# Re-interleaving the late gate projections with the decode sliding-window attention on TensorE

A Trainium2 kernel in raw Bass, reviewed for correctness before it was run.

## The reference

~~~python
import jax, jax.numpy as jnp
from jax import lax
import numpy as np
D_MODEL = 1024
BATCH = 1
SEQ = 256
DEPTH = 1
DEC_BATCH = 8
DEC_SEQ = 1
PAST_LEN = 2048
PAGE_SIZE = 128
BRANCH_W = D_MODEL // 2
SWA_HEAD_DIM = 64
SWA_HEADS = BRANCH_W // SWA_HEAD_DIM
SWA_KV_HEADS = 2
WINDOW = 128
SWA_BLOCK = 128
GDN_HEAD_DIM = 128
GDN_HEADS = BRANCH_W // GDN_HEAD_DIM
CONV_WIDTH = 4
GDN_CHUNK = 64
MEM_LEN = 256
MEM_HEADS = 4
MEM_HEAD_DIM = BRANCH_W // MEM_HEADS
N_BRANCH = 3
N_EXPERTS = 32
TOP_K = 4
D_FF = D_MODEL
SWIGLU_LIMIT = 7.0
SWIGLU_ALPHA = 1.702
MOE_BLOCK = 128
EPS = 1e-6
SWA_Q_W = SWA_HEADS * SWA_HEAD_DIM
SWA_KV_W = SWA_KV_HEADS * SWA_HEAD_DIM
GDN_W = GDN_HEADS * GDN_HEAD_DIM
GDN_CONV_W = 3 * GDN_W
MEM_W = MEM_HEADS * MEM_HEAD_DIM
GATE_W = N_BRANCH * D_MODEL
IN_SPLITS = (SWA_Q_W, SWA_KV_W, SWA_KV_W, GDN_W, GDN_W, GDN_W, GDN_W, GDN_HEADS, GDN_HEADS, MEM_W, GATE_W)
IN_WIDTH = sum(IN_SPLITS)
IN_OFFSETS = tuple(int(o) for o in np.cumsum(IN_SPLITS)[:-1])
kernel_name = 'hybrid_swa_gdn_mem_moe_step'
F32 = jnp.float32
def rms_norm(x, gain):
    xf = x.astype(F32)
    y = xf * lax.rsqrt(jnp.mean(xf * xf, axis=-1, keepdims=True) + EPS) * gain.astype(F32)
    return y.astype(x.dtype)
def l2_norm(x):
    xf = x.astype(F32)
    return xf * lax.rsqrt(jnp.sum(xf * xf, axis=-1, keepdims=True) + EPS)
def alibi_slopes(n):
    return jnp.asarray(2.0 ** (-8.0 * np.arange(1, n + 1) / n), F32)
def sliding_window_attention(q, k_all, v_all, pos0, sinks):
    B, L, H, Dh = q.shape
    KVH = k_all.shape[2]
    G = H // KVH
    QB = SWA_BLOCK if L % SWA_BLOCK == 0 else L
    NB = L // QB
    KS = QB + WINDOW
    idx = np.arange(NB)[:, None] * QB + np.arange(KS)[None, :]
    kb = k_all[:, idx]
    vb = v_all[:, idx]
    qb = q.reshape(B, NB, QB, KVH, G, Dh)
    q_pos = pos0 + np.arange(L).reshape(NB, QB)
    k_pos = pos0 - WINDOW + idx
    dist = q_pos[:, :, None] - k_pos[:, None, :]
    valid = (dist >= 0) & (dist <= WINDOW) & (k_pos[:, None, :] >= 0)
    slopes = alibi_slopes(H).reshape(KVH, G)
    s = jnp.einsum('bnqkgd,bnskd->bnkgqs', qb, kb).astype(F32) * (Dh ** -0.5)
    s = s - slopes[None, None, :, :, None, None] * dist.astype(np.float32)[None, :, None, None, :, :]
    s = jnp.where(valid[None, :, None, None, :, :], s, -jnp.inf)
    sink = jnp.broadcast_to(sinks.astype(F32).reshape(1, 1, KVH, G, 1, 1), s.shape[:-1] + (1,))
    p = jax.nn.softmax(jnp.concatenate([s, sink], axis=-1), axis=-1)[..., :-1]
    o = jnp.einsum('bnkgqs,bnskd->bnqkgd', p.astype(vb.dtype), vb)
    return o.reshape(B, L, H * Dh)
def causal_conv_silu(x, prev, w):
    L = x.shape[1]
    xp = jnp.concatenate([prev.astype(x.dtype), x], axis=1)
    y = xp[:, 0:L] * w[0]
    for j in range(1, CONV_WIDTH):
        y = y + xp[:, j:j + L] * w[j]
    return jax.nn.silu(y), xp[:, -(CONV_WIDTH - 1):]
def _to_chunks(a, n, c):
    b, h = a.shape[0], a.shape[2]
    a = a.reshape((b, n, c, h) + a.shape[3:])
    return jnp.swapaxes(jnp.swapaxes(a, 0, 1), 2, 3)
def gated_delta_rule(q, k, v, g, beta, s0):
    B, L, H, DK = q.shape
    DV = v.shape[-1]
    C = GDN_CHUNK
    pad = (-L) % C
    n = (L + pad) // C
    def prep(a):
        a = a.astype(F32)
        a = jnp.pad(a, [(0, 0), (0, pad)] + [(0, 0)] * (a.ndim - 2))
        return _to_chunks(a, n, C)
    qc = prep(q) * (DK ** -0.5)
    kc, vc, gc, bc = prep(k), prep(v), prep(g), prep(beta)
    gcum = jnp.cumsum(gc, axis=-1)
    incl = np.tril(np.ones((C, C), bool))
    strict = np.tril(np.ones((C, C), bool), -1)
    gdiff = gcum[..., :, None] - gcum[..., None, :]
    decay = jnp.where(incl, jnp.exp(jnp.where(incl, gdiff, 0.0)), 0.0)
    kb = kc * bc[..., None]
    a_mat = jnp.where(strict, jnp.einsum('nbhik,nbhjk->nbhij', kb, kc) * decay, 0.0)
    eye = jnp.eye(C, dtype=F32)
    t_mat = lax.linalg.triangular_solve(eye + a_mat, jnp.broadcast_to(eye, a_mat.shape),
                                        left_side=True, lower=True, unit_diagonal=True)
    u = jnp.einsum('nbhij,nbhjv->nbhiv', t_mat, vc * bc[..., None])
    w = jnp.einsum('nbhij,nbhjk->nbhik', t_mat, kb * jnp.exp(gcum)[..., None])
    intra = jnp.where(incl, jnp.einsum('nbhik,nbhjk->nbhij', qc, kc) * decay, 0.0)
    def step(s, inp):
        q_i, k_i, u_i, w_i, g_i, a_i = inp
        v_new = u_i - jnp.einsum('bhck,bhkv->bhcv', w_i, s)
        o = (jnp.einsum('bhck,bhkv->bhcv', q_i * jnp.exp(g_i)[..., None], s)
             + jnp.einsum('bhij,bhjv->bhiv', a_i, v_new))
        g_last = g_i[..., -1:]
        s = (s * jnp.exp(g_last)[..., None]
             + jnp.einsum('bhck,bhcv->bhkv', k_i * jnp.exp(g_last - g_i)[..., None], v_new))
        return s, o
    s_fin, o = lax.scan(step, s0.astype(F32), (qc, kc, u, w, gcum, intra))
    o = jnp.transpose(o, (1, 0, 3, 2, 4)).reshape(B, n * C, H, DV)[:, :L]
    return o, s_fin
def memory_kv(mem, mem_norm, w_mem_kv, k_norm_mem):
    B, M, _ = mem.shape
    kv = rms_norm(mem, mem_norm) @ w_mem_kv
    k, v = jnp.split(kv, 2, axis=-1)
    k = rms_norm(k.reshape(B, M, MEM_HEADS, MEM_HEAD_DIM), k_norm_mem)
    return k, v.reshape(B, M, MEM_HEADS, MEM_HEAD_DIM)
def memory_attention(q, mem_k, mem_v):
    s = jnp.einsum('blhd,bmhd->bhlm', q, mem_k.astype(q.dtype)).astype(F32) * (q.shape[-1] ** -0.5)
    p = jax.nn.softmax(s, axis=-1)
    o = jnp.einsum('bhlm,bmhd->blhd', p.astype(q.dtype), mem_v.astype(q.dtype))
    return o.reshape(q.shape[0], q.shape[1], -1)
def moe_ffn(x2, w_router, b_router, w_mlp1, b_mlp1, w_mlp2, b_mlp2):
    T, D = x2.shape
    logits = x2.astype(F32) @ w_router.astype(F32) + b_router.astype(F32)
    top_val, top_idx = lax.top_k(logits, TOP_K)
    gate = jax.nn.softmax(top_val, axis=-1)
    n_rows = T * TOP_K
    flat_e = top_idx.reshape(-1).astype(jnp.int32)
    flat_tok = jnp.repeat(jnp.arange(T, dtype=jnp.int32), TOP_K)
    flat_g = gate.reshape(-1)
    order = jnp.argsort(flat_e)
    se, stok, sg = flat_e[order], flat_tok[order], flat_g[order]
    counts = jax.ops.segment_sum(jnp.ones((n_rows,), jnp.int32), flat_e, num_segments=N_EXPERTS)
    starts = jnp.cumsum(counts) - counts
    padded = (counts + MOE_BLOCK - 1) // MOE_BLOCK * MOE_BLOCK
    pends = jnp.cumsum(padded)
    pstarts = pends - padded
    dest = pstarts[se] + jnp.arange(n_rows, dtype=jnp.int32) - starts[se]
    n_blocks = -(-n_rows // MOE_BLOCK) + N_EXPERTS
    n_slots = n_blocks * MOE_BLOCK
    slot_tok = jnp.zeros((n_slots,), jnp.int32).at[dest].set(stok)
    slot_gate = jnp.zeros((n_slots,), F32).at[dest].set(sg)
    block_e = jnp.minimum(jnp.searchsorted(pends, jnp.arange(n_blocks, dtype=jnp.int32) * MOE_BLOCK, side='right'),
                          N_EXPERTS - 1)
    def expert_block(args):
        tok, gb, e = args
        hmid = x2[tok] @ w_mlp1[e] + b_mlp1[e]
        glu = jnp.minimum(hmid[:, :D_FF], SWIGLU_LIMIT)
        lin = jnp.clip(hmid[:, D_FF:], -SWIGLU_LIMIT, SWIGLU_LIMIT)
        act = glu * jax.nn.sigmoid(SWIGLU_ALPHA * glu) * (lin + 1.0)
        y = act @ w_mlp2[e] + b_mlp2[e]
        return y.astype(F32) * gb[:, None]
    ys = lax.map(expert_block, (slot_tok.reshape(n_blocks, MOE_BLOCK), slot_gate.reshape(n_blocks, MOE_BLOCK), block_e))
    out = jnp.zeros((T, D), F32).at[slot_tok].add(ys.reshape(n_slots, D))
    return out.astype(x2.dtype)
def hybrid_layer(x, pos0, win_k, win_v, gdn_state, conv_state, mem_k, mem_v,
                 ln1_gain, w_in, q_norm_swa, k_norm_swa, swa_sinks, conv_w, a_log, dt_bias, gdn_norm,
                 q_norm_mem, w_branch, w_out, ln2_gain, w_router, b_router, w_mlp1, b_mlp1, w_mlp2, b_mlp2):
    B, L, D = x.shape
    h = rms_norm(x, ln1_gain)
    proj = h @ w_in
    (q_s, k_s, v_s, q_g, k_g, v_g, z_g, a_g, b_g, q_m, gate_logits) = jnp.split(proj, IN_OFFSETS, axis=-1)
    q_s = rms_norm(q_s.reshape(B, L, SWA_HEADS, SWA_HEAD_DIM), q_norm_swa)
    k_s = rms_norm(k_s.reshape(B, L, SWA_KV_HEADS, SWA_HEAD_DIM), k_norm_swa)
    v_s = v_s.reshape(B, L, SWA_KV_HEADS, SWA_HEAD_DIM)
    k_all = jnp.concatenate([win_k.astype(k_s.dtype), k_s], axis=1)
    v_all = jnp.concatenate([win_v.astype(v_s.dtype), v_s], axis=1)
    o_swa = sliding_window_attention(q_s, k_all, v_all, pos0, swa_sinks)
    new_win_k, new_win_v = k_all[:, -WINDOW:], v_all[:, -WINDOW:]
    qkv, new_conv = causal_conv_silu(jnp.concatenate([q_g, k_g, v_g], axis=-1), conv_state, conv_w)
    qg, kg, vg = jnp.split(qkv, [GDN_W, 2 * GDN_W], axis=-1)
    qg = l2_norm(qg.reshape(B, L, GDN_HEADS, GDN_HEAD_DIM))
    kg = l2_norm(kg.reshape(B, L, GDN_HEADS, GDN_HEAD_DIM))
    vg = vg.reshape(B, L, GDN_HEADS, GDN_HEAD_DIM)
    beta = jax.nn.sigmoid(b_g.astype(F32))
    g = -jnp.exp(a_log.astype(F32)) * jax.nn.softplus(a_g.astype(F32) + dt_bias.astype(F32))
    o_g, new_s = gated_delta_rule(qg, kg, vg, g, beta, gdn_state)
    o_g = rms_norm(o_g.astype(x.dtype), gdn_norm) * jax.nn.silu(z_g.reshape(B, L, GDN_HEADS, GDN_HEAD_DIM))
    q_m = rms_norm(q_m.reshape(B, L, MEM_HEADS, MEM_HEAD_DIM), q_norm_mem)
    o_m = memory_attention(q_m, mem_k, mem_v)
    branches = jnp.stack([o_swa, o_g.reshape(B, L, GDN_W), o_m], axis=2)
    gates = jax.nn.sigmoid(gate_logits.reshape(B, L, N_BRANCH, D))
    mixed = jnp.einsum('blnc,ncd->blnd', branches, w_branch)
    x = x + jnp.sum(gates * mixed, axis=2) @ w_out
    h2 = rms_norm(x, ln2_gain)
    x = x + moe_ffn(h2.reshape(B * L, D), w_router, b_router, w_mlp1, b_mlp1, w_mlp2, b_mlp2).reshape(B, L, D)
    return x, new_win_k, new_win_v, new_s.astype(gdn_state.dtype), new_conv
def setup_inputs(seed: int = 0) -> dict:
    key = jax.random.key(seed)
    ks = iter(jax.random.split(key, 40))
    def nrm(shape, scale):
        return scale * jax.random.normal(next(ks), shape, F32)
    def gain(shape):
        return 1.0 + nrm(shape, 0.02)
    a_log = jnp.log(jax.random.uniform(next(ks), (DEPTH, GDN_HEADS), F32, 1.0, 16.0))
    dt = jnp.exp(jax.random.uniform(next(ks), (DEPTH, GDN_HEADS), F32, float(np.log(1e-3)), float(np.log(1e-1))))
    dt_bias = dt + jnp.log(-jnp.expm1(-dt))
    return {
        'x_prompt': nrm((BATCH, SEQ, D_MODEL), 1.0),
        'x_sample': nrm((DEC_BATCH, DEC_SEQ, D_MODEL), 1.0),
        'cache_swa_k': nrm((DEPTH, DEC_BATCH, WINDOW, SWA_KV_HEADS, SWA_HEAD_DIM), 1.0),
        'cache_swa_v': nrm((DEPTH, DEC_BATCH, WINDOW, SWA_KV_HEADS, SWA_HEAD_DIM), 1.0),
        'state_gdn': nrm((DEPTH, DEC_BATCH, GDN_HEADS, GDN_HEAD_DIM, GDN_HEAD_DIM), 0.1),
        'state_conv': nrm((DEPTH, DEC_BATCH, CONV_WIDTH - 1, GDN_CONV_W), 1.0),
        'cache_mem_k': nrm((DEPTH, DEC_BATCH, MEM_LEN, MEM_HEADS, MEM_HEAD_DIM), 1.0),
        'cache_mem_v': nrm((DEPTH, DEC_BATCH, MEM_LEN, MEM_HEADS, MEM_HEAD_DIM), 1.0),
        'mem_prompt': nrm((BATCH, MEM_LEN, D_MODEL), 1.0),
        'ln1_gain': gain((DEPTH, D_MODEL)),
        'w_in': nrm((DEPTH, D_MODEL, IN_WIDTH), D_MODEL ** -0.5),
        'q_norm_swa': gain((DEPTH, SWA_HEAD_DIM)),
        'k_norm_swa': gain((DEPTH, SWA_HEAD_DIM)),
        'swa_sinks': nrm((DEPTH, SWA_HEADS), 0.5),
        'conv_w': nrm((DEPTH, CONV_WIDTH, GDN_CONV_W), CONV_WIDTH ** -0.5),
        'a_log': a_log,
        'dt_bias': dt_bias,
        'gdn_norm': gain((DEPTH, GDN_HEAD_DIM)),
        'q_norm_mem': gain((DEPTH, MEM_HEAD_DIM)),
        'k_norm_mem': gain((DEPTH, MEM_HEAD_DIM)),
        'mem_norm': gain((DEPTH, D_MODEL)),
        'w_mem_kv': nrm((DEPTH, D_MODEL, 2 * MEM_W), D_MODEL ** -0.5),
        'w_branch': nrm((DEPTH, N_BRANCH, BRANCH_W, D_MODEL), BRANCH_W ** -0.5),
        'w_out': nrm((DEPTH, D_MODEL, D_MODEL), D_MODEL ** -0.5),
        'ln2_gain': gain((DEPTH, D_MODEL)),
        'w_router': nrm((DEPTH, D_MODEL, N_EXPERTS), D_MODEL ** -0.5),
        'b_router': nrm((DEPTH, N_EXPERTS), 0.01),
        'w_mlp1': nrm((DEPTH, N_EXPERTS, D_MODEL, 2 * D_FF), D_MODEL ** -0.5),
        'b_mlp1': nrm((DEPTH, N_EXPERTS, 2 * D_FF), 0.01),
        'w_mlp2': nrm((DEPTH, N_EXPERTS, D_FF, D_MODEL), D_FF ** -0.5),
        'b_mlp2': nrm((DEPTH, N_EXPERTS, D_MODEL), 0.01),
    }
def reference(x_prompt, x_sample, cache_swa_k, cache_swa_v, state_gdn, state_conv, cache_mem_k, cache_mem_v,
              mem_prompt, ln1_gain, w_in, q_norm_swa, k_norm_swa, swa_sinks, conv_w, a_log, dt_bias, gdn_norm,
              q_norm_mem, k_norm_mem, mem_norm, w_mem_kv, w_branch, w_out, ln2_gain, w_router, b_router,
              w_mlp1, b_mlp1, w_mlp2, b_mlp2):
    xp, xs = x_prompt, x_sample
    Bp = xp.shape[0]
    swa_kp, swa_vp, swa_ks, swa_vs = [], [], [], []
    gdn_p, gdn_s, conv_p, conv_s, mem_kp, mem_vp = [], [], [], [], [], []
    for l in range(DEPTH):
        lw = (ln1_gain[l], w_in[l], q_norm_swa[l], k_norm_swa[l], swa_sinks[l], conv_w[l], a_log[l], dt_bias[l],
              gdn_norm[l], q_norm_mem[l], w_branch[l], w_out[l], ln2_gain[l], w_router[l], b_router[l],
              w_mlp1[l], b_mlp1[l], w_mlp2[l], b_mlp2[l])
        mk, mv = memory_kv(mem_prompt, mem_norm[l], w_mem_kv[l], k_norm_mem[l])
        zero_win = jnp.zeros((Bp, WINDOW, SWA_KV_HEADS, SWA_HEAD_DIM), xp.dtype)
        zero_s = jnp.zeros((Bp, GDN_HEADS, GDN_HEAD_DIM, GDN_HEAD_DIM), xp.dtype)
        zero_conv = jnp.zeros((Bp, CONV_WIDTH - 1, GDN_CONV_W), xp.dtype)
        xp, pk, pv, ps, pc = hybrid_layer(xp, 0, zero_win, zero_win, zero_s, zero_conv, mk, mv, *lw)
        xs, sk, sv, ss, sc = hybrid_layer(xs, PAST_LEN, cache_swa_k[l], cache_swa_v[l], state_gdn[l], state_conv[l],
                                          cache_mem_k[l], cache_mem_v[l], *lw)
        swa_kp.append(pk); swa_vp.append(pv); swa_ks.append(sk); swa_vs.append(sv)
        gdn_p.append(ps); gdn_s.append(ss); conv_p.append(pc); conv_s.append(sc)
        mem_kp.append(mk); mem_vp.append(mv)
    return (xp, xs,
            jnp.stack(swa_kp), jnp.stack(swa_vp), jnp.stack(swa_ks), jnp.stack(swa_vs),
            jnp.stack(gdn_p), jnp.stack(gdn_s), jnp.stack(conv_p), jnp.stack(conv_s),
            jnp.stack(mem_kp), jnp.stack(mem_vp))
_drawn_inputs = setup_inputs
def setup_inputs(seed=0):
    import zlib
    import numpy as np
    out = dict(_drawn_inputs(seed))
    spreads = {}
    factors = {'q_norm_swa': 17.095,
     'k_norm_swa': 2.918,
     'q_norm_mem': 8.0,
     'k_norm_mem': 2.913,
     'mem_norm': 2.931,
     'b_mlp1': 8.0,
     'b_mlp2': 23.529,
     'swa_sinks': 52.443,
     'gdn_norm': 16.294,
     'b_router': 3.923,
     'ln2_gain': 3.119}
    for name, (base, spread) in spreads.items():
        noise = np.random.default_rng([zlib.crc32(name.encode()), seed]).standard_normal(out[name].shape)
        drawn = base * np.exp(spread * noise) if base else spread * noise
        out[name] = __import__('jax').numpy.asarray(drawn.astype(out[name].dtype))
    for name, factor in factors.items():
        out[name] = (out[name] * factor).astype(out[name].dtype)
    return out
~~~

## The kernel before

This version passed the check below.

Parts that the change does not touch are left out, as marked.

~~~python
from contextlib import ExitStack
import concourse.bass as bass
from concourse import mybir
F32 = mybir.dt.float32
BF16 = mybir.dt.bfloat16
I32 = mybir.dt.int32
U32 = mybir.dt.uint32
ALU = mybir.AluOpType
ACT = mybir.ActivationFunctionType
AX = mybir.AxisListType.X
P = 128
D = 1024
KD = D // P
NP_TOK = 256
NB = 8
T = NP_TOK + NB
EPS = 1e-6
NEG = -1e30
HD_S, H_S, KV_S, WIN = 64, 8, 2, 128
HD_G, H_G = 128, 4
HD_M, H_M, MEM = 128, 4, 256
N_EXP, TOP_K = 32, 4
LIMIT, ALPHA = 7.0, 1.702
SLOTS, SLOT = 12, 2048
PRE_SLOTS = 8
BLK = 64
EXTRA = 16
N_ITEM = N_EXP + EXTRA + 2
N_BLK = -(-T // BLK)
CONV_FLAT = 3 + NP_TOK + 4 * NB
OFF_Z, OFF_AB, OFF_QM, OFF_GATE = 2304, 2816, 2824, 3336
BRANCHES = (0, 1, 2)
TOK = [(0, P), (P, P), (2 * P, NB)]
INVERSE = [
# ... lines 35 to 56 left out
INV_COPIES = sum(step[3][0] == "copy" for step in INVERSE)
# ... lines 58 to 62 left out
CHAINS = {
# ... lines 64 to 93 left out
PRIMED = ("put", "y_evac")
# ... lines 95 to 97 left out
def build_program(nc, ctx, A, O):
    sems, signalled = {}, {}
    where = {name: (chain, i) for chain, steps in CHAINS.items() for i, (name, _) in enumerate(steps)}
    def handle(name):
        if name not in sems:
            sems[name] = ctx.enter_context(nc.semaphore(name))
# ... lines 104 to 123 left out
    ring = ctx.enter_context(nc.sbuf_tensor("ring", [P, SLOTS, SLOT], F32))
    ARENA = 28632
    arena = ctx.enter_context(nc.sbuf_tensor("arena", [P, ARENA], F32))
# ... lines 127 to 164 left out
    G = grid(G_flat, T)
# ... lines 166 to 188 left out
    B = [ctx.enter_context(nc.psum_tensor(f"bank{i}", [P, 512], F32)) for i in range(8)]
# ... lines 190 to 194 left out
    PC_MKV = len(pieces)
    pieces += [columns(w_mkv, 256 * i) for i in range(4)]
    PC_IN = len(pieces)
    pieces += [columns(w_in, 256 * i) for i in range(OFF_Z // 256)]
    N_PROJ = len(pieces)
    PC_LATE = {}
# ... lines 201 to 205 left out
    PC_SWA = len(pieces)
# ... lines 207 to 209 left out
    PC_STATE = len(pieces)
# ... lines 211 to 213 left out
    PC_BR = {}
# ... lines 215 to 220 left out
    PC_MK = len(pieces)
    pieces += [[(0, SLOT, 512, mk[:, 4 * i:4 * i + 4, :])] for i in range(4)]
    pieces += branch_pieces(BRANCHES[1])
    PC_MV = len(pieces)
    pieces += [[(0, SLOT, 512, mv[:, 4 * i:4 * i + 4, :])] for i in range(4)]
    pieces += branch_pieces(BRANCHES[2])
    PC_OUT = len(pieces)
    pieces += [columns(w_out, 256 * i) for i in range(4)]
    N_PRE = len(pieces)
    SPARE_FREE = [("gdn_stored", 1), ("gdn_stored", 1), ("ms_q", 1)]
# ... lines 231 to 248 left out
    N_SPARE = len(SPARE_FREE)
# ... lines 250 to 267 left out
    OB = [(B[5], B[6], B[7]), (B[0], B[1], B[2])]
    LATE_BANKS = [2, 3, 0, 1, 3, 4, 5] + [6 + n % 2 for n in range(7, 17)] + [1 + (n + 1) % 2 for n in range(17, 23)] + [7, 3, 3, 3, 3]
    n_store = [0]
    HN = [4, 5, 8, 4]
    HN_BASE = [0, 4, 9, 17]
# ... lines 273 to 307 left out
    OUTER_BANKS = [4, 5, 6, 7, 0, 1, 2, 4]
# ... lines 309 to 523 left out
    def _(pe):
        def mm(out, lhsT, rhs, start=True, stop=True):
            return nc.tensor.matmul(out, lhsT, rhs, start=start, stop=stop, skip_group_check=True)
        def tr(out, in_):
            n = in_.shape[0]
            return nc.tensor.transpose(out, in_, ident[0:n, 0:n])
        def stay_awake(bank, n, width=512):
            for _ in range(n):
                mm(bank[:, 0:width], ones, xT_flat[:, 0:width])
# ... lines 533 to 537 left out
            if g == 8:
                pe.wait_ge(*at("mem_landed", 16))
            if g >= 4:
                if g - 4 >= 8:
                    pe.wait_ge(*at("tr_evac_dve", 4 + g - 11))
                else:
                    pe.wait_ge(*at("tr_evac_dve" if g % 2 else "tr_evac_act", (g - 4) // 2 + 1))
            src = x_nat if g < 8 else mem_nat
            for c in range(2):
                ins = tr(B[g % 4][:, P * c:P * c + P], src[:, c, P * k:P * k + P])
            if g < 8:
                ins = tr(B[g % 4][:, 2 * P:T], xs_nat[0:NB, P * k:P * k + P])
            ins.then_inc(sem("x_T"), 1)
        def layer_sums(i, n, squares):
            pe.wait_ge(*at("ln_sq", i + 1))
            for k in range(KD):
                ins = mm(B[4 + i][:, 0:n], ones, squares[:, n * k:n * k + n], start=(k == 0), stop=(k == KD - 1))
            ins.then_inc(sem("ln_ss"), 1)
        layer_sums(0, T, G_flat)
        pe.wait_ge(*at("prm_landed", 160))
        tr(B[7][:, 0:76], prm[0:76, :]).then_inc(sem("prm_T"), 1)
        pe.wait_ge(*at("cst_landed", 16))
        for c in range(12):
            ins = tr(B[6][:, 24 * c:24 * c + 24], cst_nat[0:24, P * c:P * c + P])
        ins.then_inc(sem("cst_T"), 1)
        layer_sums(1, NP_TOK, cv_flat)
        def project(i, half, n, rhs):
            if half == 0:
                has_landed(pe, i)
            if n >= 4:
                pe.wait_ge(*at("proj_evac", n - 3))
            w = grid(slot(i), 256)
            for k in range(KD):
                if n == 0:
                    pe.wait_ge(*at("hT_ready", k + 1))
                ins = mm(B[n % 4][:, 0:T], w[:, k, P * half:P * half + P], rhs[:, k, :], start=(k == 0), stop=(k == KD - 1))
            ins.then_inc(sem("proj"), 1)
        def late(n, after=None, blocks=range(KD)):
            if blocks[0] == 0:
                has_landed(pe, PC_LATE[n // 2])
                if after is not None:
                    pe.wait_ge(*at("late_out", after + 1))
            w = grid(slot(PC_LATE[n // 2]), 256)
            a = P * (n % 2)
            for k in blocks:
                ins = mm(B[LATE_BANKS[n]][:, 0:T], w[:, k, a:a + P], hT[:, k, :], start=(k == 0), stop=(k == KD - 1))
            if blocks[-1] == KD - 1:
                ins.then_inc(sem("late_ps"), 1)
        def branch(j, chunks=range(8)):
            for d in chunks:
                i = PC_BR[BRANCHES[j]] + d // 4
                has_landed(pe, i)
                w = grid(slot(i), 512)
                m = 8 * j + d
                if m >= 4:
                    pe.wait_ge(*at("merged", m - 3))
                for c in range(4):
                    ins = mm(B[4 + m % 4][:, 0:T], w[:, c, P * (d % 4):P * (d % 4) + P], oT[:, 4 * BRANCHES[j] + c, :],
                             start=(c == 0), stop=(c == 3))
                ins.then_inc(sem("branch"), 1)
        def norm_sums(s, lhsT, squares=G_flat):
            pe.wait_ge(*at("hn_sq", s + 1))
            for i in range(HN[s]):
                if i >= 4 or s:
                    pe.wait_ge(*at("hn_rt", max(HN_BASE[s], HN_BASE[s] + i - 3) if i >= 4 else HN_BASE[s]))
                mm(B[4 + i % 4][:, 0:T], lhsT, squares[:, T * i:T * i + T]).then_inc(sem("hn_ss"), 1)
        for n in range(4):
            project(n // 2, n % 2, n, hT)
        pe.wait_ge(*at("memTn_ready", 8))
        for n in range(4, 12):
            i, c = n // 2, n % 2
            has_landed(pe, i)
            pe.wait_ge(*at("proj_evac", n - 3))
            w = grid(slot(i), 256)
            for k in range(KD):
                ins = mm(B[n % 4][:, 0:256], memTn[:, k, P * c:P * c + P], w[:, k, :], start=(k == 0), stop=(k == KD - 1))
            ins.then_inc(sem("proj"), 1)
        pe.wait_ge(*at("const_ready", 3))
        pe.wait_ge(*at("cst_done", 1))
        pe.wait_ge(*at("colp_ready", 1))
        norm_sums(0, ones)
        for n in range(12, 30):
            project(PC_IN + (n - 12) // 2, n % 2, n, hT)
        pe.wait_ge(*at("wab_landed", 16))
        pe.wait_ge(*at("hn_rt", 4))
        for k in range(KD):
            ins = mm(B[4][0:8, 0:T], w_ab[:, k, :], hT[:, k, :], start=(k == 0), stop=(k == KD - 1))
        ins.then_inc(sem("ab_ps"), 1)
        pe.wait_ge(*at("proj_evac", 28))
        late(0)
        late(1)
        pe.wait_ge(*at("ab_T", 1))
        for c, (a, n) in enumerate(TOK):
            ins = tr(B[5][0:n, 8 * c:8 * c + 8], ab_T[0:8, a:a + n])
        ins.then_inc(sem("ab_nT"), 1)
        pe.wait_ge(*at("ab_done", 1))
        norm_sums(1, blk64)
        pe.wait_ge(*at("proj_evac", 30))
        late(2)
        late(3)
        norm_sums(2, ones)
        pe.wait_ge(*at("memkv_ready", 1))
        pe.wait_ge(*at("hn_rt", HN_BASE[3]))
        for c in range(2):
            for h in range(H_M):
                ins = tr(B[6 + c][:, P * h:P * h + P], Kn[:, c, P * h:P * h + P])
            ins.then_inc(sem("kmT_ps"), 1)
        pe.wait_ge(*at("conv_saved", 1))
        pe.wait_ge(*at("late_out", 4))
        cs = grid(conv_save, 27)
        for c in range(12):
            ins = tr(B[c // 4][0:27, P * (c % 4):P * (c % 4) + P], cs[:, c, :])
            if c % 4 == 3:
                ins.then_inc(sem("conv_rows_ps"), 1)
        late(4)
        late(5)
        late(6)
        def attend(tag, n, between, scores, values, part_n):
            if tag == "mm":
                pe.wait_ge(*at("late_out", 7))
            for i in range(n):
                if i >= 2:
                    pe.wait_ge(*at(tag + "_s_evac", i - 1))
                scores(i, B[i % 2]).then_inc(sem(tag + "_s"), 1)
            for i in between:
                late(i, after=i - 2 if i > between[1] else None)
            for i in range(n):
                pe.wait_ge(*at(tag + "_p", 1))
                if i >= 2:
                    pe.wait_ge(*at(tag + "_pT", i - 1))
                part_n(i, B[2 + i % 2]).then_inc(sem(tag + "_pT_ps"), 1)
                if i:
                    values(i - 1)
            values(n - 1)
        pe.wait_ge(*at("hn_done", HN_BASE[3]))
        pe.wait_ge(*at("KmT_ready", 2))
        pe.wait_ge(*at("conv_rows_ready", 3))
        def mm_scores(i, bank):
            h, q = i // 2, i % 2
            return mm(bank[:, 0:256], qm[:, h, P * q:P * q + P], KmT[:, h, :])
        def mm_turn(i, bank):
            tr(bank[:, 0:P], mm_s[:, i, 0:P])
            return tr(bank[:, P:2 * P], mm_s[:, i, P:2 * P])
        def mm_values(i):
            h, q = i // 2, i % 2
            pe.wait_ge(*at("mm_pT", i + 1))
            if q == 0 and h >= 2:
                pe.wait_ge(*at("mm_o", h - 1))
            for c in range(2):
                ins = mm(B[4 + h % 2][:, P * q:P * q + P], Vm[:, c, P * h:P * h + P], mm_pT[:, i % 2, P * c:P * c + P],
                         start=(c == 0), stop=(c == 1))
            ins.then_inc(sem("mm_o_ps"), 1)
        attend("mm", 8, (7, 8, 9), mm_scores, mm_values, mm_turn)
        stay_awake(B[3], 1, T)
        pe.wait_ge(*at("late_out", 10))
        pe.wait_ge(*at("mm_o", 4))
        for j in range(2):
            tr(B[6][:, P * j:P * j + P], vsT[:, P * j:P * j + P])
        tr(B[6][:, 2 * P:3 * P], qsk[:, 4, P:2 * P]).then_inc(sem("swa_nat"), 1)
        tr(B[7][0:NB, 0:P], qsk[:, 4, 2 * P:T])
        tr(B[7][0:NB, P:2 * P], vsT[:, 2 * P:T]).then_inc(sem("swa_nat"), 1)
        stay_awake(B[3], 2, T)
        pe.wait_ge(*at("k_dup", 1))
        pe.wait_ge(*at("swa_rows_ready", 2))
        def sw_scores(i, bank):
            r = HD_S * (i % 2)
            q, k = qsk[r:r + HD_S, i // 2, :], k_dup[r:r + HD_S, i // 4, :]
            mm(bank[:, 0:P], q[:, 0:P], k[:, 0:P])
            return mm(bank[:, P:3 * P], q[:, P:2 * P], k[:, 0:2 * P])
        def sw_turn(i, bank):
            for c in range(3):
                ins = tr(bank[:, P * c:P * c + P], sw_s3[:, i, P * c:P * c + P])
            return ins
        def sw_values(i):
            r, v = HD_S * (i % 2), HD_S * (i // 4)
            pe.wait_ge(*at("sw_pT", i + 1))
            if i % 2 == 0 and i >= 4:
                pe.wait_ge(*at("sw_o", i // 2 - 1))
            out = B[4 + (i // 2) % 2][r:r + HD_S, :]
            mm(out[:, 0:P], kv_nat[:, v:v + HD_S], sw_pT[:, i % 2, 0:P])
            mm(out[:, P:2 * P], kv_nat[:, v:v + HD_S], sw_pT[:, i % 2, P:2 * P], stop=False)
            mm(out[:, P:2 * P], kv_nat[:, P + v:P + v + HD_S], sw_pT[:, i % 2, 2 * P:3 * P],
               start=False).then_inc(sem("sw_o_ps"), 1)
        attend("sw", 8, (10, 11, 12, 13, 14), sw_scores, sw_values, sw_turn)
        stay_awake(B[3], 1, T)
        pe.wait_ge(*at("sw_o", 4))
        has_landed(pe, PC_SWA)
        kc, vc = grid(slot(PC_SWA)[:, 0:1024], P), grid(slot(PC_SWA)[:, 1024:2048], P)
        for b in range(NB):
            ins = tr(B[b // 4][:, P * (b % 4):P * (b % 4) + P], kc[:, b, :])
            if b % 4 == 3:
                ins.then_inc(sem("ss_kT_ps"), 1)
        stay_awake(B[3], 3, T)
        pe.wait_ge(*at("ss_q", 1))
        mm(B[3][0:64, 0:1], ss_prod, ones[:, 0:1])
        mm(B[3][0:64, 1:2], rows64[0:1, 0:64], ones[0:1, 0:1])
        mm(B[3][0:64, 2:3], rows64[0:1, 64:128], ones[0:1, 0:1]).then_inc(sem("ss_new"), 1)
        for b in range(NB):
            pe.wait_ge(*at("ss_kT", b // 4 + 1))
            ins = mm(B[2][:, 8 * b:8 * b + 8], sw_kT[:, b, :], q_bd[:, 8 * b:8 * b + 8])
        ins.then_inc(sem("ss_s"), 1)
        pe.wait_ge(*at("ss_sT", 1))
        tr(B[4][0:64, 0:P], ss_T).then_inc(sem("ss_rows"), 1)
        late(15, after=13)
        pe.wait_ge(*at("ss_p", 1))
        mm(B[3][:, 0:64], ss_pb[0:64, :], ident[0:64, 0:64])
        tr(B[5][:, 0:64], ss[0:64, 0:P]).then_inc(sem("ss_pT_ps"), 1)
        pe.wait_ge(*at("ss_pT", 1))
        for b in range(NB):
            ins = mm(B[2][:, 8 * b:8 * b + 8], vc[:, b, :], ss_pT[:, 8 * b:8 * b + 8])
        ins.then_inc(sem("ss_o_ps"), 1)
        late(16, after=14)
        pe.wait_ge(*at("ss_done", 1))
        pe.wait_ge(*at("decay_ready", 1))
        for c in range(2):
            mm(B[0][:, 4 * c:4 * c + 4], tri_incl, g_n[:, c, :])
            ins = mm(B[0][:, 8 + 4 * c:12 + 4 * c], ones, g_n[:, c, :])
        ins.then_inc(sem("gd_cum"), 1)
        for c in range(2):
            for h in range(H_G):
                ins = mm(B[1 + c][:, P * h:P * h + P], g_n[:, c, h:h + 1].broadcast_to([P, P]), tri_incl)
            ins.then_inc(sem("gd_row"), 1)
        for c in range(2):
            for h in range(H_G):
                ins = mm(B[3 + c][:, P * h:P * h + P], beta_n[:, c, h:h + 1].broadcast_to([P, P]), ident)
            ins.then_inc(sem("gd_brow"), 1)
        pe.wait_ge(*at("late_out", 17))
        for c in range(2):
            for h in range(H_G):
                k = cv[:, 4 + h, P * c:P * c + P]
                ins = mm(B[5 + c][:, P * h:P * h + P], k, k)
            ins.then_inc(sem("gd_kk"), 1)
        for c in range(2):
            if c:
                pe.wait_ge(*at("gd_cum_evac", 1))
                stay_awake(B[0], 2, T)
            for h in range(H_G):
                ins = mm(B[7 if c == 0 else 0][:, P * h:P * h + P], cv[:, 4 + h, P * c:P * c + P], cv[:, h, P * c:P * c + P])
            ins.then_inc(sem("gd_qk"), 1)
        pe.wait_ge(*at("gd_dec", 2))
        for c in range(2):
            if c:
                stay_awake(B[2], 3, T)
            for h in range(H_G):
                ins = tr(B[1 + c][:, P * h:P * h + P], cv[:, 4 + h, P * c:P * c + P])
            ins.then_inc(sem("gd_kn"), 1)
        pe.wait_ge(*at("gd_at", 2))
        for c in range(2):
            for h in range(H_G):
                ins = tr(B[3 + c][:, P * h:P * h + P], cv[:, 8 + h, P * c:P * c + P])
            ins.then_inc(sem("gd_vn"), 1)
        pe.wait_ge(*at("gd_qk_done", 2))
        for s, (kind, a, b, _) in enumerate(INVERSE):
            for c in range(2):
                if s:
                    pe.wait_ge(*at(*inverse_out(s - 1, c)))
                bank = B[(5, 6, 7, 0)[2 * (s % 2) + c]]
                for h in range(H_G):
                    m = 4 * c + h
                    out = bank[:, P * h:P * h + P]
                    ins = tr(out, inv[a][:, m, :]) if kind == "turn" else mm(out, inv[a][:, m, :], inv[b][:, m, :])
                ins.then_inc(sem("inv_ps"), 1)
            if s == 0:
                pe.wait_ge(*at("gd_kdec", 2))
                late(17)
            else:
                n, q = 18 + (s - 1) // 4, (s - 1) % 4
                late(n, after=n - 2 if n > 18 else None, blocks=range(2 * q, 2 * q + 2))
        for c in range(2):
            pe.wait_ge(*at(*inverse_out(len(INVERSE) - 1, c)))
        pe.wait_ge(*at("gd_vbeta", 2))
        def per_head(bank, left, right, name, **kw):
            for h in range(H_G):
                ins = mm(bank[:, P * h:P * h + P], left(h), right(h), **kw)
            if name:
                ins.then_inc(sem(name), 1)
        pe.wait_ge(*at("late_out", 23))
        T_inv = inv[3]
        per_head(B[1], lambda h: T_inv[:, h, :], lambda h: v_beta[:, h, :], "gd_v0")
        late(23, blocks=range(0, 2))
        pe.wait_ge(*at("gd_v0_evac", 1))
        per_head(B[2], lambda h: k_dec[:, h, :], lambda h: v_new[:, h, :], "gd_s1")
        per_head(B[3], lambda h: v_new[:, h, :], lambda h: intra[:, h, :], "gd_o0")
        late(23, blocks=range(2, 4))
        pe.wait_ge(*at("gd_s1_evac", 1))
        per_head(B[4], lambda h: cv[:, 4 + h, P:2 * P], lambda h: s_one[:, h, :], "gd_ks")
        late(23, blocks=range(4, 6))
        pe.wait_ge(*at("gd_r", 1))
        per_head(B[1], lambda h: T_inv[:, 4 + h, :], lambda h: r_new[:, h, :], "gd_v1")
        late(23, blocks=range(6, 8))
        pe.wait_ge(*at("gd_v1_evac", 1))
        for h in range(H_G):
            mm(B[5][:, P * h:P * h + P], s_one[:, h, :], q_dec[:, h, :], stop=False)
            ins = mm(B[5][:, P * h:P * h + P], v_new[:, h, :], intra[:, 4 + h, :], start=False)
        ins.then_inc(sem("gd_o1"), 1)
        per_head(B[2], lambda h: k_dec[:, 4 + h, :], lambda h: v_new[:, h, :], "gd_s2")
        stay_awake(B[0], 3, T)
        pe.wait_ge(*at("gdn_state_ready", 1))
        pe.wait_ge(*at("gs_kq", 1))
        for i in range(32):
            if i % 16 == 0:
                has_landed(pe, PC_STATE + i // 16)
            g, j = i % 4, i // 4
            ins = mm(B[j // 4][32 * g:32 * g + 32, P * (j % 4):P * (j % 4) + P], gs[:, 2 * i:2 * i + 32],
                     slot(PC_STATE + i // 16)[:, P * (i % 16):P * (i % 16) + P])
        ins.then_inc(sem("gs_ps"), 1)
        mm(B[2][:, 0:32], ones, gs_qk)
        mm(B[2][:, 32:96], ones[0:8, :], gs_dg[0:8, :]).then_inc(sem("gs_sums"), 1)
        late(24)
        pe.wait_ge(*at("gs_half_dve", 1))
        pe.wait_ge(*at("gs_half_act", 1))
        for j in range(8):
            ins = tr(B[5 + j // 4][:, P * (j % 4):P * (j % 4) + P], gs_by_row[:, P * j:P * j + P])
        ins.then_inc(sem("gs_back"), 1)
        late(25, after=24)
        pe.wait_ge(*at("gs_v", 1))
        tr(B[2][:, 0:P], vn_copies)
        tr(B[2][:, P:2 * P], k_copies).then_inc(sem("gs_rows"), 1)
        late(26, after=25)
        pe.wait_ge(*at("late_out", 24))
        for j in range(8):
            t, g = j // 4, j % 4
            if g == 0:
                pe.wait_ge(*at("gs_mask", t + 1))
            if j == 7:
                late(27, after=26, blocks=range(0, 4))
                pe.wait_ge(*at("gs_state_ready", 1))
            mm(B[OUTER_BANKS[j]][:, :], gs_nat[32 * g:32 * g + 32, P:2 * P],
               vn_mask[t][32 * g:32 * g + 32, :, :].rearrange("p a b -> p (a b)")).then_inc(sem("gs_outer"), 1)
        late(27, after=26, blocks=range(4, 8))
        pe.wait_ge(*at("gs_state_ready", 8))
        for h in range(H_M):
            ins = tr(B[0][0:NB, P * h:P * h + P], qm[:, h, 2 * P:T])
        ins.then_inc(sem("ms_q_ps"), 1)
        norm_sums(3, ones, sq3)
        pe.wait_ge(*at("hn_rt", 21))
        pe.wait_ge(*at("ms_q", 1))
        for b in range(NB):
            if b >= 2:
                pe.wait_ge(*at("ms_mul", b - 1))
            mm(B[1 + b % 2][:, :], pick8[0:8, b, :], q_nat8[0:8, :]).then_inc(sem("ms_qb"), 1)
            branch(0, [b])
        pe.wait_ge(*at("o_ready", 1))
        branch(1, [0, 1])
        pe.wait_ge(*at("late_out", 28))
        pe.wait_ge(*at("ms_s", 8))
        for c in range(2):
            ins = tr(B[0][0:32, P * c:P * c + P], ms_T[:, 32 * c:32 * c + 32])
        ins.then_inc(sem("ms_rows"), 1)
        branch(1, [2, 3])
        pe.wait_ge(*at("ms_p", 1))
        for c in range(2):
            ins = tr(B[1][:, 32 * c:32 * c + 32], ms[0:32, P * c:P * c + P])
        ins.then_inc(sem("ms_pT_ps"), 1)
        branch(1, [4])
        pe.wait_ge(*at("ms_pT", 1))
        for b in range(NB):
            i = PC_MV + b // 2
            has_landed(pe, i)
            v = grid(slot(i), 512)
            for c in range(2):
                ins = mm(B[2 + b // 4][32 * (b % 4):32 * (b % 4) + 32, :], ms_pT[:, 32 * c:32 * c + 32],
                         v[:, 2 * (b % 2) + c, :], start=(c == 0), stop=(c == 1))
            ins.then_inc(sem("ms_o_ps"), 1)
        branch(1, [5])
        for j in range(2):
            pe.wait_ge(*at("ms_o_evac", j + 1))
            for h in range(H_M):
                ins = tr(B[j][:, P * h:P * h + P], ms_pv[:, j, P * h:P * h + P])
            ins.then_inc(sem("ms_oT"), 1)
        branch(1, [6, 7])
        pe.wait_ge(*at("ms_done", 1))
        branch(2)
        def router_round(i):
            pe.wait_ge(*at("x1", 4 * i + 4))
            for k in range(4 * i, 4 * i + 4):
                g = 32 * (k % 4)
                ins = mm(B[5][g:g + 32, 0:T], w_rt[:, k, :], xT[:, k, :], start=(i == 0), stop=(i == 1))
            ins.then_inc(sem("lg_ps"), 1)
        def square_round(i):
            pe.wait_ge(*at("ln_sq", 4 * i + 6))
            for k in range(4 * i, 4 * i + 4):
                g = 32 * (k % 4)
                ins = mm(B[6][g:g + 32, 0:T], ones[:, 0:32], G[:, k, :], start=(i == 0), stop=(i == 1))
            ins.then_inc(sem("sq_ps"), 1)
        def rows_of_h2(c, j):
            a, n = TOK[c]
            pe.wait_ge(*at("gain_x", 4 * j + 4))
            for k in range(4):
                ins = tr(B[H2_BANKS[c][j]][0:n, P * k:P * k + P], hT[:, 4 * j + k, a:a + n])
            ins.then_inc(sem("h2_nat_ps"), 1)
        pe.wait_ge(*at("merged", 24))
        for d in range(8):
            i = PC_OUT + d // 2
            has_landed(pe, i)
            w = grid(slot(i), 256)
            if d >= 4:
                pe.wait_ge(*at("x1", d - 3))
            for k in range(KD):
                ins = mm(B[d % 4][:, 0:T], w[:, k, P * (d % 2):P * (d % 2) + P], mT[:, k, :], start=(k == 0), stop=(k == KD - 1))
            ins.then_inc(sem("out_ps"), 1)
            if d == 4:
                pe.wait_ge(*at("b_landed", 16))
                for f in range(16):
                    ins = tr(B[7][:, 32 * f:32 * f + 32], b1_nat[0:32, P * f:P * f + P])
                ins.then_inc(sem("b1_ps"), 1)
        pe.wait_ge(*at("wrt_ready", 1))
        router_round(0)
        pe.wait_ge(*at("x1", 8))
        router_round(1)
        square_round(0)
        square_round(1)
# ... lines 950 to 961 left out
        rows_of_h2(2, 1)
        stay_awake(B[5], 2)
        pe.wait_ge(*at("sel", 1))
        for c, (a, n) in enumerate(TOK):
# ... lines 966 to 968 left out
        ins.then_inc(sem("rank"), 1)
        stay_awake(B[4], 2)
        def gather_rows(u):
            pe.wait_ge(*at("pick_0", u + 1))
# ... lines 973 to 993 left out
        H, TB, YB, SB = B[0:2], B[2:4], B[4], B[5:8]
# ... lines 995 to 1093 left out
        BIAS_PAIR = 8
# ... lines 1095 to 1440 left out
    def _(dve):
# ... lines 1442 to 1848 left out
        E_STEPS = 12
# ... lines 1850 to 1938 left out
_INS = ['x_prompt', 'x_sample', 'cache_swa_k', 'cache_swa_v', 'state_gdn', 'state_conv', 'cache_mem_k', 'cache_mem_v',
# ... lines 1940 to 1942 left out
_OUTS = [('y_p', (1, 256, 1024)), ('y_s', (8, 1, 1024)), ('swa_kp', (1, 1, 128, 2, 64)), ('swa_vp', (1, 1, 128, 2, 64)),
# ... lines 1944 to 1946 left out
def kernel(**inputs):
# ... lines 1948 to 1953 left out
    for name in _INS:
        a = _np.ascontiguousarray(inputs[name])
        arrays[f"in_{name}"] = a
        A[name] = nc.dram_tensor(f"in_{name}", a.shape, _mybir.dt.from_np(a.dtype), kind="ExternalInput").ap()
    for name, shape in _OUTS:
        O[name] = nc.dram_tensor(f"out_{name}", shape, _mybir.dt.float32, kind="ExternalOutput").ap()
# ... lines 1960 to 1963 left out
~~~

## The change

The decode sliding-window section leaves TensorE waiting on short round trips to the other engines. The change spreads the eight K-blocks of late projection 15 among the per-sequence score matmuls, with its last block after the score signal. It also pulls projection 16 forward, into the wait for the softmax. The gap that projection 16 used to cover, before `ss_done`, is filled with dummy matmuls that keep the array clock warm.

~~~diff
--- before.py
+++ after.py
@@ -734,20 +734,23 @@
         mm(B[3][0:64, 2:3], rows64[0:1, 64:128], ones[0:1, 0:1]).then_inc(sem("ss_new"), 1)
         for b in range(NB):
             pe.wait_ge(*at("ss_kT", b // 4 + 1))
             ins = mm(B[2][:, 8 * b:8 * b + 8], sw_kT[:, b, :], q_bd[:, 8 * b:8 * b + 8])
+            if b < 7:
+                late(15, after=13, blocks=[b])
         ins.then_inc(sem("ss_s"), 1)
+        late(15, after=13, blocks=[7])
         pe.wait_ge(*at("ss_sT", 1))
         tr(B[4][0:64, 0:P], ss_T).then_inc(sem("ss_rows"), 1)
-        late(15, after=13)
+        late(16, after=14)
         pe.wait_ge(*at("ss_p", 1))
         mm(B[3][:, 0:64], ss_pb[0:64, :], ident[0:64, 0:64])
         tr(B[5][:, 0:64], ss[0:64, 0:P]).then_inc(sem("ss_pT_ps"), 1)
         pe.wait_ge(*at("ss_pT", 1))
         for b in range(NB):
             ins = mm(B[2][:, 8 * b:8 * b + 8], vc[:, b, :], ss_pT[:, 8 * b:8 * b + 8])
         ins.then_inc(sem("ss_o_ps"), 1)
-        late(16, after=14)
+        stay_awake(B[3], 3, T)
         pe.wait_ge(*at("ss_done", 1))
         pe.wait_ge(*at("decay_ready", 1))
         for c in range(2):
             mm(B[0][:, 4 * c:4 * c + 4], tri_incl, g_n[:, c, :])
~~~

## The check

The check is the build for the chip, then a run in the instruction-level simulator with its race detector on. The run must end, and the outputs must be finite and agree with the reference within bounds. The ways it can end:

A. it passes
B. a data race: two accesses to the same memory (SBUF, PSUM or DRAM) that nothing orders, a PSUM bank conflict among them
C. a semaphore race: a wait that different increments can meet, or an increment or clear that is not ordered with a wait and can change what the wait sees
D. deadlock or hang: instructions wait on each other for ever, whether the build finds the cycle, the simulator stops, or the run times out
E. NaN or inf turns up in an output or on the way
F. wrong values: finite, but they differ from the reference by more than the check allows
G. a read of memory that was never written or still holds another tile's data, or an access out of bounds
H. the build refuses the kernel: no space, an operand or instruction that the hardware rules do not allow, or a check of the builder such as low-precision accumulation
I. the chip stops the program with an error

## The review, before the run

The consumer code on the other engines is left out, so the review works from the TensorE stream and the semaphore names.

**Banks of the moved projections.** `LATE_BANKS` gives n=13→7, 14→6, 15→7 and 16→6. `late(15, after=13)` waits for `late_out` 14, so the previous tenant of bank 7 is gone. `late(16, after=14)` waits for `late_out` 15, which does the same for bank 6. The decode section otherwise uses banks 0 to 5. Later users of these banks, `gd_kk` in 5 and 6 and `gd_qk` in 7 and 0, follow `pe.wait_ge(*at("late_out", 17))`. Safe.

**Accumulation.** Blocks [0]…[6] and then [7] all reach bank 7. Only k=0 has start and only k=7 has stop. The interleaved score matmuls start in bank 2. The Trainium skill's PSUM page limits a start's clearing to its own bank and quadrants, so the partial sum in bank 7 survives.

**Counts.** `late_ps` is raised only by the call whose `blocks[-1] == KD - 1`, so projection 15 raises it once. `has_landed` and the `after` wait run once, at block 0. `late` has its own local `ins`, and b=7 issues no block, so `ss_s` still hangs on the eighth score matmul. `late_ps` for 15 and 16 stays in order. Slot release by that count is unaffected.

**Deadlock.** PE now needs `late_out` 14 before it raises `ss_s`, and `late_out` 15 before it reaches the `ss_p` wait. The inputs, projections 13 and 14, were issued inside `attend("sw", ...)`, well before. A cycle would need their evacuation to be queued on its engine behind work that waits, directly or not, for something PE raises only after the wait in question. That is possible but unnatural. The piece for projection 16 is also needed earlier. It depends on ring slots whose former contents were consumed long before.

**The dummy matmuls.** `stay_awake(B[3], 3, T)` writes `B[3][:, 0:264]` on all 128 partitions. Its operands `ones` and `xT_flat` are not in question; its destination is. Shortly before, `mm(B[3][:, 0:64], ss_pb[0:64, :], ident[0:64, 0:64])` put live data in columns 0:64. By shape, that is the new token's probability replicated over partitions. It has to be multiplied by the new V and added to the cached-value sum in `B[2]`.

The wait nearest before the dummies is `pe.wait_ge(*at("ss_pT", 1))`. By name it says that the transposed cached probabilities from `B[5]` are in SBUF. It covers the read of `B[3]` only if that read comes earlier on the signalling engine, or that engine had already waited for it. A natural schedule copies `B[5]` first, because PE is blocked on it. It then reads `B[3]` while PE runs the eight value matmuls, or after `ss_o_ps`.

In either of those schedules only `ss_done` proves that `B[3]` has been consumed. The dummies are issued before `pe.wait_ge(*at("ss_done", 1))`. The old code wrote only `B[2]` and bank 6 in this window, and first reused bank 3 at `gd_brow`, after `ss_done`. The earlier `stay_awake(B[3], 3, T)`, before `ss_q`, ran while bank 3 held nothing live. This line deserves the least trust.

If the read is late, a TensorE write and another engine's read of the same bank and quadrants are unordered. The skill's PSUM page calls this a collision whichever columns are involved. Here the columns overlap too, so the new-token term could also be garbage. The detector should report the race before any value comparison.

**Numerics.** K order and operands of the projections are unchanged. Shapes, dtypes and indices are unchanged as well.

The line passes only if the product with `B[3]` comes before the `ss_pT` signal on the same engine, or that engine had already waited for it, which the visible code does not show.

A 0.32, B 0.56, C 0.01, D 0.06, E 0.01, F 0.03, G 0.005, H 0.005, I 0.00.

Forecast: B

## The result

The version failed with a data race.

~~~text
PsumBankConflict: PSUM bank conflict (core 0): PE WRITE(bank3) and the earlier DVE READ(bank3) both use PSUM bank 3, partitions 0-31, and nothing orders them: the earlier instruction is DVE instruction #262 and engine PE is only synchronized with DVE instructions through #261. Two engines may not access one 2048-byte PSUM bank within the same 32-partition quadrant at the same time, reads included and whether or not their bytes overlap (here partitions 0-127 on DVE and 0-127 on PE): the bank is one single-ported RAM per partition and the hardware does not arbitrate. On trn2 the NEFF runs to completion and NRT reports TRAINIUM_NC_ERROR_TYPE_PSUM_COLLISION (NRT_EXEC_COMPLETED_WITH_ERR, code 1004), a colliding read can return corrupted data and a colliding Activation or DVE write is mostly dropped; measured for every pairing of a PE write, an Activation read or write and a DVE read or write in one block, clean across quadrants and across banks. Order the two with a semaphore wait, or put them on different banks. (neuron-cc's scheduler fences such pairs, in a pass concourse does not run; Tile serializes the accesses to each PSUM bank.)
Prior Instruction I-4517 : DVE TensorTensor out=[dt.float32@arena_set+23784:[[28632, 128], [1, 64]]] in=[dt.float32@bank3_set:[[512, 128], [1, 64]], dt.float32@arena_set+8544:[[28632, 128], [1, 8], [0, 8]]] op=AluOpType.mult  update:S[dve_step]++1
Current Instruction I-1411 :  PE Matmult out=[dt.float32@bank3_set:[[512, 128], [1, 264]]] in=[dt.float32@arena_set+2744:[[28632, 128], [1, 264]], dt.float32@arena_set+128:[[28632, 128], [1, 128]]] start_tensor_calc=True stop_tensor_calc=True tile_size=(128, 128) tile_position=(0, 0) 
~~~

## The repair

A later version passed the same check. Against the failing version:

~~~diff
--- before.py
+++ after.py
@@ -743,19 +743,19 @@
         tr(B[4][0:64, 0:P], ss_T).then_inc(sem("ss_rows"), 1)
         late(16, after=14)
         pe.wait_ge(*at("ss_p", 1))
         mm(B[3][:, 0:64], ss_pb[0:64, :], ident[0:64, 0:64])
         tr(B[5][:, 0:64], ss[0:64, 0:P]).then_inc(sem("ss_pT_ps"), 1)
         pe.wait_ge(*at("ss_pT", 1))
         for b in range(NB):
             ins = mm(B[2][:, 8 * b:8 * b + 8], vc[:, b, :], ss_pT[:, 8 * b:8 * b + 8])
         ins.then_inc(sem("ss_o_ps"), 1)
-        stay_awake(B[3], 3, T)
+        stay_awake(B[1], 3, T)
         pe.wait_ge(*at("ss_done", 1))
         pe.wait_ge(*at("decay_ready", 1))
         for c in range(2):
             mm(B[0][:, 4 * c:4 * c + 4], tri_incl, g_n[:, c, :])
             ins = mm(B[0][:, 8 + 4 * c:12 + 4 * c], ones, g_n[:, c, :])
         ins.then_inc(sem("gd_cum"), 1)
         for c in range(2):
             for h in range(H_G):
                 ins = mm(B[1 + c][:, P * h:P * h + P], g_n[:, c, h:h + 1].broadcast_to([P, P]), tri_incl)
~~~

## Why

**The fault.** The changed line is `stay_awake(B[3], 3, T)`, placed between the `ss_o_ps` increment and `pe.wait_ge(*at("ss_done", 1))`. With T = 264 it writes columns 0 to 263 of bank 3 on all 128 partitions. The values are meant to be ignored, but the access is a real PSUM write.

Bank 3 was still in use. A few lines earlier, `mm(B[3][:, 0:64], ss_pb[0:64, :], ident[0:64, 0:64])` put a 128 by 64 product there for another engine to consume. The tool shows the consumer: a DVE TensorTensor multiply that reads `bank3_set:[[512, 128], [1, 64]]`. Its other operand is eight values per partition, each repeated eight times. That fits the new token's probabilities times its V.

**How the message comes about.**
1. PE writes the product to bank 3, transposes into bank 5 and raises `ss_pT_ps`.
2. PE waits on `ss_pT`, then issues the eight value matmuls into bank 2.
3. PE issues the dummies into bank 3 without a further wait. At that point it is known to follow DVE only through instruction #261.
4. The read of bank 3 is DVE #262, one instruction beyond what PE has waited for.

The reported PE instruction has the dummy's shape: 264 output columns, a 264-column moving operand and a 128-column stationary one. Other calls to `stay_awake(B[3], …, T)` have the same shape. The 128-partition, 64-column read picks out this one, and so does the repair, which alters only this call.

The older version was safe because this window held `late(16, after=14)`, which writes bank 6. PE came back to bank 3 only at `gd_brow`, behind the `ss_done` wait. Moving projection 16 forward and filling its place with dummies put a bank 3 write ahead of that wait.

**The repair.** Only one line differs: `stay_awake(B[3], 3, T)` becomes `stay_awake(B[1], 3, T)`. It is a cure, because the dummies no longer touch the bank that DVE is reading.

Bank 1 is idle at that point. Its last tenant in this section is the second half of the `ss_kT_ps` transposes. PE waited for `ss_kT` to reach 2 before the score matmuls with b from 4 to 7. Its next tenant is `gd_row` for c = 0, also written by PE, later in program order. Those four 128-column matmuls each start afresh and replace the whole bank, so nothing of the dummies is left for a reader.

The rest of the change stays exactly as in the failing version, and the later version passed: projection 15 spread over the score loop, its last block after `ss_s`, and `late(16, after=14)` ahead of the `ss_p` wait. Those lines therefore do not cause the race by themselves, though moving projection 16 made the gap that the dummies fill, and the deadlock that the review left open does not occur in the passing run.

Putting the dummies in bank 3 after the `ss_done` wait should also be ordered, if `ss_done` follows the multiply as its name suggests. They would then no longer cover the wait. Not run.

**Not settled.** The printed code does not show that #261 is the instruction behind `ss_pT`. That is inferred from its being the nearest wait. No run shows whether the values would also have been wrong, since the detector stopped first.

## On a chip

Yes, it can do harm when the dummy matmuls and the DVE read overlap in time: the Trainium skill's PSUM page and the tool message both say that the run then completes with status 1004 and the colliding read can return corrupted data. Dummies that finished before the read would replace its operand in columns 0:64, by the code. Whether the two meet in a given run depends on timing that is not shown.

## The review in hindsight

The forecast was right, and so was the place. The deciding step was to treat the dummy matmuls as ordinary writers of bank 3 and to ask which wait proves the `ss_pb` product consumed. The review saw that `ss_pT` speaks for the data from bank 5, and that `ss_done` comes only after the dummies. It then argued that an engine on which PE is blocked would serve bank 5 first and read bank 3 next. The report fits this: PE is synchronized with DVE through #261, and the read is #262.

The order on DVE could not be read from the printed lines, and the review said so. The suspicion about a deadlock was fairly left open, and the passing repair closes it. There is no real flaw to name.

## What to carry to other kernels

A matmul issued only to keep the array busy is still a write to a PSUM bank, so check its destination like any other: who last wrote live data there, who reads it, and which wait shows that the read is done. When work is moved out of a gap and filler put in its place, compare the filler's bank with that of the work it replaces. A wait on one result of an engine does not cover that engine's next instruction. For a filler bank, check that its last reader has already been waited for, that no accumulation group is open there, and that its next access is ordered after the filler and does not depend on what the filler overwrote.
